# A change to a kernel

A Trainium2 kernel in raw Bass. Each change is traced through the code before it is run; then its result is given, and at the end why.

## The inputs

From the reference program:

~~~python
D_MODEL = 1024
BATCH = 1
SEQ = 1024
DEPTH = 1
DEC_BATCH = 8
DEC_SEQ = 8
PAST_LEN = 1024
PAGE_SIZE = 128
MIX_WIDTH = D_MODEL
LRU_WIDTH = MIX_WIDTH // 2
LRU_BLOCKS = 8
LRU_BLOCK = LRU_WIDTH // LRU_BLOCKS
CONV_WIDTH = 4
LRU_C = 8.0
ATTN_HEADS = 8
HEAD_DIM = (MIX_WIDTH - LRU_WIDTH) // ATTN_HEADS
KV_HEADS = 2
GROUP = ATTN_HEADS // KV_HEADS
WINDOW = 128
ROPE_THETA = 10000.0
N_MEM = 256
X_HEADS = 4
X_HEAD_DIM = D_MODEL // X_HEADS
D_FF = 2816
EPS = 1e-6
Q_WIDTH = ATTN_HEADS * HEAD_DIM
KV_WIDTH = KV_HEADS * HEAD_DIM
IN_COLS = 2 * LRU_WIDTH + Q_WIDTH + 2 * KV_WIDTH
kernel_name = 'hymba_rglru_swa_macaron_memxattn_step'
~~~

The reference program's inputs, by name, type and shape:

~~~text
x_prompt: float32 [1, 1024, 1024]
x_sample: float32 [8, 8, 1024]
mem_prompt: float32 [1, 256, 1024]
cache_mem_k: float32 [1, 8, 256, 4, 256]
cache_mem_v: float32 [1, 8, 256, 4, 256]
cache_swa_k: float32 [1, 8, 128, 2, 64]
cache_swa_v: float32 [1, 8, 128, 2, 64]
state_conv: float32 [1, 8, 3, 512]
state_lru_h: float32 [1, 8, 512]
g_ffn1: float32 [1, 1024]
w1_gate: float32 [1, 1024, 2816]
w1_up: float32 [1, 1024, 2816]
w1_down: float32 [1, 2816, 1024]
g_mix: float32 [1, 1024]
w_in: float32 [1, 1024, 1792]
conv_w: float32 [1, 4, 512]
conv_b: float32 [1, 512]
w_a: float32 [1, 8, 64, 64]
b_a: float32 [1, 512]
w_i: float32 [1, 8, 64, 64]
b_i: float32 [1, 512]
lam: float32 [1, 512]
sink: float32 [1, 8]
g_lru_out: float32 [1, 512]
g_attn_out: float32 [1, 512]
w_out: float32 [1, 1024, 1024]
g_xattn: float32 [1, 1024]
g_mem: float32 [1, 1024]
w_cq: float32 [1, 1024, 1024]
w_ck: float32 [1, 1024, 1024]
w_cv: float32 [1, 1024, 1024]
w_co: float32 [1, 1024, 1024]
g_ffn2: float32 [1, 1024]
w2_gate: float32 [1, 1024, 2816]
w2_up: float32 [1, 1024, 2816]
w2_down: float32 [1, 2816, 1024]
g_final: float32 [1024]
~~~

## The kernel

This version passes the check below. Parts that the changes do not touch are left out, as marked.

~~~python
from contextlib import ExitStack
import numpy as np
import concourse.bass as bass
from concourse import mybir
F32 = mybir.dt.float32
F32R = mybir.dt.float32r
ALU = mybir.AluOpType
ACT = mybir.ActivationFunctionType
AX_X = mybir.AxisListType.X
P = 128
D = 1024
KT = D // P
SEQ = 1024
NS, LS = 8, 8
TS = NS * LS
T = TS + SEQ
# ... lines 17 to 23 left out
WIN = 128
NB = SEQ // WIN
KVH = 2
GRP = NH // KVH
NM = 256
# ... lines 29 to 31 left out
IN_T = (2 * LRU + NH * HD + 2 * KVH * HD) // P
NEG = -1.0e30
CH = [(0, 364), (364, 362), (726, 362)]
NC = len(CH)
M_U, M_G, M_Q, M_K, M_V = 0, 4, 8, 12, 13
DOWN_BANKS = (6, 7, 0, 3, 1, 4, 2, 5)
COLS = {}
_n = 0
for _name, _w in [("g_ffn1", KT), ("g_mix", KT), ("g_xattn", KT), ("g_ffn2", KT), ("g_mem", KT), ("g_final", KT),
                  ("g_lru_out", LT), ("g_attn_out", LT), ("conv_w", 4 * LT), ("conv_b", LT), ("b_a", LT),
                  ("b_i", LT), ("lam", LT), ("sink", NH), ("sink_s", 4), ("h0", LT * NS), ("hist", LT * NS * 3)]:
    COLS[_name] = (_n, _w)
    _n += _w
NCST = _n
# ... lines 46 to 52 stand in the diff
SUM0 = {k: sum(1 if j == "mem" else NC for j in NORMS[:n]) for n, k in enumerate(NORMS)}
SPLIT0 = {k: n * NC * KT for n, k in enumerate(("ffn1", "mix", "cat", "xattn", "co", "ffn2"))}
def groups_before(pair):
    return max(base + (min(pair, b) - a) * each for a, b, base, each in GROUPS if pair > a) if pair else 0
class Steps:
    def __init__(self, eng, sem, base=0):
        self.eng, self.sem, self.base, self.n = eng, sem, base, 0
    def mark(self, ins):
        self.n += 1
        ins.then_inc(self.sem, 1)
        return self.base + self.n
    def done(self, ins):
        self.eng.wait_ge(self.sem, self.mark(ins))
def build(nc, t_in, t_out):
    ctx = ExitStack()
    with ctx:
        def sem(name):
            return ctx.enter_context(nc.semaphore(name))
        START = 16512
        LIMIT = 229344
        def at(name, shape, off, dt=F32):
            size = 4 * int(np.prod(shape[1:]))
            assert off % 32 == 0 and off + size <= LIMIT, (name, off, size)
            return nc.alloc_sbuf_tensor_at(name, shape, dt, offset=off)
        ROW = 4 * T
        X0 = START
        A0 = X0 + KT * ROW
        RS0 = A0 + 2 * KT * ROW
        W0 = RS0 + ROW
        C0 = W0 + 6 * 4096
        P0 = C0 + 928 + 512 + 576
        x = at("x", [P, KT, T], X0)
        act_hi = at("act_hi", [P, KT, T], A0, F32R)
        act_lo = at("act_lo", [P, KT, T], A0 + KT * ROW, F32R)
        rstd = at("rstd", [P, T], RS0)
# ... lines 88 to 93 stand in the diff
        small = at("small", [P, NSM], C0 + 1440)
        ACC0 = P0 + 68608
        lrup = at("lrup", [P, 8, LT], ACC0 + 2 * ROW)
        acc = at("acc", [P, T], ACC0)
        sq = at("sq", [P, T], ACC0 + ROW)
        ff_raw_up = at("ff_raw_up", [P, KT, P], P0)
        ff_raw_down = at("ff_raw_down", [P, KT, P], P0 + 4096)
# ... lines 101 to 108 left out
        mix = at("mix", [P, IN_T, T], P0)
# ... lines 110 to 112 left out
        bd = at("bd", [P, LT, 2, P], P0 + M_V * ROW)
        mem_kT = at("mem_kT", [P, KT, NM], P0 + M_G * ROW)
        mem_v = at("mem_v", [P, 2, D], P0 + M_G * ROW + 8192)
        mem_raw = at("mem_raw", [P, KT, NM], P0 + M_G * ROW + 8192)
        cur = [A0]
        def here(name, shape, dt=F32):
            tns = at(name, shape, cur[0], dt)
            cur[0] += -(-4 * int(np.prod(shape[1:])) // 32) * 32
            assert cur[0] <= RS0, name
            return tns
        rope_cos = here("rope_cos", [P, T])
        rope_sin = here("rope_sin", [P, T])
        masks = here("masks", [P, 2, 2 * WIN])
# ... lines 126 to 131 left out
        v_b = here("v_b", [P, WIN])
        v_n = [here(f"v_n{s}", [P, KVH * HD]) for s in range(2)]
        rot_q = here("rot_q", [P, GRP, WIN])
        rot_k = here("rot_k", [P, WIN])
        st8 = here("st8", [P, 8, NH])
        memn_hi = here("memn_hi", [P, KT, NM], F32R)
        memn_lo = here("memn_lo", [P, KT, NM], F32R)
# ... lines 139 to 163 left out
        ps = ctx.enter_context(nc.psum_tensor("ps", [P, 8, 512], F32))
# ... lines 165 to 167 left out
        def cd(name, j):
            return cst[:, bass.ds(j + COLS[name][0], 1)]
# ... lines 170 to 186 left out
        w_split = [sem(f"w_split{s}") for s in range(2)]
        w_mm = [sem(f"w_mm{s}") for s in range(2)]
# ... lines 189 to 203 left out
        lru_normed = sem("lru_normed")
        swa_tab = sem("swa_tab")
        rope_tab = sem("rope_tab")
        rot_mm, rope_done = sem("rot_mm"), sem("rope_done")
        sc_mm, sc_taken, nmax_done, exp_done, p_done = (
            sem("sc_mm"), sem("sc_taken"), sem("nmax_done"), sem("exp_done"), sem("p_done"))
        pt_mm, pt_ev = sem("pt_mm"), sem("pt_ev")
# ... lines 211 to 216 stand in the diff
        s_rot_mm, s_rope, s_sc_mm, s_nmax, s_exp, s_p = (
            sem("s_rot_mm"), sem("s_rope"), sem("s_sc_mm"), sem("s_nmax"), sem("s_exp"), sem("s_p"))
        s_pt_mm, s_pt_ev, s_pv_mm, s_o_ev = sem("s_pt_mm"), sem("s_pt_ev"), sem("s_pv_mm"), sem("s_o_ev")
        x_tab = sem("x_tab")
        ckv_in = [sem(f"ckv_in{s}") for s in range(2)]
        xq_st, x_sc_mm, x_nmax, x_exp, x_p = sem("xq_st"), sem("x_sc_mm"), sem("x_nmax"), sem("x_exp"), sem("x_p")
        x_pt_mm, x_pt_ev, x_pv_mm, x_o_ev, x_own = (
# ... lines 224 to 230 left out
        def _(sp):
            def load_gu(f, w, t, first=False):
                if not first:
# ... lines 234 to 236 left out
            def load_down(f, w, j, first=False):
                if not first:
# ... lines 239 to 241 left out
            def load_ffn(f, w):
                load_gu(f, w, 1)
                load_down(f, w, 0, first=True)
                load_gu(f, w, 2)
                load_gu(f, w, 3)
                with sp.Fori(1, FI - 1) as i:
# ... lines 248 to 251 left out
            def load_pairs(a, b):
                with sp.Fori(a, b) as p:
                    for s in range(2):
                        sp.wait_ge(w_split[s], p)
# ... lines 256 to 258 left out
            for c, (o, n) in enumerate(CH):
                sp.dma_start(x[:, :, o:o + n], t_in["x"][:, :, o:o + n]).then_inc(x_in[c], 16)
                if c == 0:
                    load_gu(f, t_in["w_ffn1"], 0, first=True)
# ... lines 263 to 269 left out
            load_pairs(1, PAIR_KV + 1)
            sp.wait_ge(w_mm[1], groups_before(PAIR_KV))
            for dst, src in ((rotm, "rotm"), (rope_cos, "cos"), (rope_sin, "sin"), (ident, "ident")):
                sp.dma_start(dst[:, :], t_in[src]).then_inc(rope_tab, 16)
            sp.dma_start(masks[:, :, :], t_in["masks"]).then_inc(swa_tab, 16)
# ... lines 275 to 280 left out
            load_pairs(PAIR_KV + 1, PAIR_CO)
            sp.wait_ge(w_mm[1], groups_before(PAIR_CO))
# ... lines 283 to 289 left out
            with sp.Fori(1, NS // 2) as i:
# ... lines 291 to 293 left out
            load_pairs(PAIR_CO + 1, PAIRS)
            f = ffn["ffn2"]
            sp.wait_ge(act_lo_done, SPLIT0["co"] + NC * KT)
            sp.wait_ge(w_split[0], PAIRS)
            sp.wait_ge(w_split[1], PAIRS)
            load_gu(f, t_in["w_ffn2"], 0, first=True)
            load_ffn(f, t_in["w_ffn2"])
        @block.gpsimd
        def _(pool):
            def split(raw, hi, lo, steps, last=None):
                one = ones[:, :].unsqueeze(1).to_broadcast([P, KT, P])
                steps.done(pool.tensor_tensor(hi[:, :, :], raw[:, :, :], one, ALU.mult))
                ins = pool.tensor_tensor(lo[:, :, :], raw[:, :, :], hi[:, :, :].bitcast(F32), ALU.subtract)
                steps.done(ins) if last is None else ins.then_inc(last, 1)
            def split_gu(f, t, s):
                pool.wait_ge(f["gu_in"], (t + 1) * 32)
                steps = Steps(pool, f["pool_own"], t * 3)
                split(w_raw[0], w_hi[s], w_lo[s], steps)
                split(ff_raw_up, up_hi[s], up_lo[s], steps, f["gu_split"])
            def split_down(f, j):
                pool.wait_ge(f["dn_in"], (j + 1) * 32)
                steps = Steps(pool, f["pool_dn"], j * 3)
                split(w_raw[1], dn_hi[0], dn_lo[0], steps)
                split(ff_raw_down, dn_hi[1], dn_lo[1], steps, f["dn_split"])
            def split_ffn(f):
# ... lines 319 to 323 left out
                with pool.Fori(1, FI - 1) as i:
# ... lines 325 to 332 left out
            def split_plain(s, p):
                pool.wait_ge(w_in[s], (p + 1) * 16)
                split(w_raw[s], w_hi[s], w_lo[s], Steps(pool, w_pool, p * 2 + s), w_split[s])
            f = ffn["ffn1"]
            pool.wait_ge(ones_set, 1)
            split_gu(f, 0, 0)
            split_ffn(f)
# ... lines 340 to 350 stand in the diff
            split_gu(f, 0, 0)
            pool.wait_ge(w_mm[1], groups_before(PAIRS))
            split_ffn(f)
        @block.tensor
        def _(pe):
            def three(out, pairs, first, last):
                ins = None
                for n, (wh, wl, ah, al) in enumerate(pairs):
                    end = last and n == len(pairs) - 1
                    pe.matmul(out, wh, ah, start=(first and n == 0), stop=False)
                    pe.matmul(out, wh, al, start=False, stop=False)
                    ins = pe.matmul(out, wl, ah, start=False, stop=end)
                return ins
            def product(out, wh, wl, c, feed):
                o, n = CH[c]
                for k in range(KT):
                    if feed:
                        pe.wait_ge(act_lo_done, SPLIT0[feed] + c * KT + k + 1)
                    ins = three(out, [(wh[:, k, :], wl[:, k, :], act_hi[:, k, o:o + n], act_lo[:, k, o:o + n])],
                                k == 0, k == KT - 1)
                return ins
# ... lines 372 to 378 left out
            def gu(f, t, s, feed=None, taken=None, norm=None):
                pe.wait_ge(f["gu_split"], t + 1)
                for c, (o, n) in enumerate(CH):
                    if taken:
                        taken(c)
                    product(ps[:, c, 0:n], w_hi[s], w_lo[s], c, feed).then_inc(f["gate_mm"], 1)
# ... lines 385 to 387 left out
            def down(f, j, t_before):
                pe.wait_ge(f["dn_split"], j + 1)
                for n_ in range(KT * NC):
# ... lines 391 to 398 left out
                    three(ps[:, bank, 0:n], [(dn_hi[s][:, m, :], dn_lo[s][:, m, :], hid_hi[s][:, o:o + n],
                                              hid_lo[s][:, o:o + n]) for s in range(2)], True, True)\
                        .then_inc(f["dn_mm"], 1)
            def ffn_layer(f, key, before):
# ... lines 403 to 415 left out
                with pe.Fori(1, FI) as i:
# ... lines 417 to 420 left out
            def tile(stage, p, s, n0, feed=None, norm=None):
                pe.wait_ge(w_split[s], p + 1)
                for c, (o, n) in enumerate(CH):
                    pe.wait_ge(g_ev[stage], n0 + c + 1)
                    ins = product(ps[:, 3 * s + c, 0:n], w_hi[s], w_lo[s], c, feed)
                    ins.then_inc(w_mm[s], 1)
                    if norm and c == 1:
                        sum_squares(norm, CH, KT)
            def plain(stage, pair0, pairs, feed, norm=None):
                tile(stage, pair0, 0, 0, feed=feed, norm=norm)
                tile(stage, pair0, 1, NC)
                with pe.Fori(1, pairs) as i:
                    for s in range(2):
                        tile(stage, i + pair0, s, i * (2 * NC) + s * NC)
            pe.wait_ge(ones_set, 1)
            ffn_layer(ffn["ffn1"], "ffn1", lambda: None)
            def lru_gates(ct):
                pe.wait_ge(conv_back, ct + 1)
                if ct == 0:
                    pe.wait_ge(bd_in, 16)
                    pe.wait_ge(ssq_ev, SUM0["mix"] + NC)
                for j in range(2 * NC):
# ... lines 443 to 446 left out
                    pe.matmul(ps[:, 6 + n_ % 2, 0:n], bd[:, ct, j // NC, :], mix[:, M_U + ct, o:o + n],
                              start=True, stop=True).then_inc(lru_mm, 1)
            plain("in", PAIR_IN, 4, "mix", norm="mix")
# ... lines 450 to 454 left out
            sum_squares("lru", CH, LT)
            pe.wait_ge(ssq_ev, SUM0["lru"] + NC)
            sum_squares("mem", [(0, NM)], 1)
            pe.wait_ge(ssq_ev, SUM0["mem"] + 1)
            pe.wait_ge(g_ev["in"], 6 + 3 * IN_T)
            pe.wait_ge(rope_tab, 64)
# ... lines 461 to 472 stand in the diff
                pe.wait_ge(rope_done, b + 1)
                pe.wait_ge(sc_taken, b + 1)
                for h in range(NH):
                    kv, g = divmod(h, GRP)
                    r = slice(kv * HD, kv * HD + HD)
                    for half in range(2):
                        k = k_r[1 - s] if half == 0 else k_r[s]
                        ins = pe.matmul(ps[:, h // 2, (h % 2) * 256 + half * WIN:(h % 2) * 256 + half * WIN + WIN],
# ... lines 481 to 487 stand in the diff
                pe.wait_ge(pt_ev, b * 2 + kv + 1)
                for g in range(GRP):
                    for half in range(2):
                        ins = pe.transpose(ps[:, 4 + half, g * WIN:(g + 1) * WIN],
# ... lines 492 to 550 stand in the diff
            pe.wait_ge(pt_ev, NB * 2 + 1)
            for b in range(NS):
                pe.transpose(ps[0:LS, 4 + b // 4, (b % 4) * P:(b % 4 + 1) * P], mix[:, M_V, b * LS:(b + 1) * LS],
                             ident[:, :]).then_inc(s_rot_mm, 1)
            pe.wait_ge(s_rope, 1)
            pe.wait_ge(sc_taken, NB + 1)
            for b in range(NS):
                for kv in range(KVH):
                    r = slice(kv * HD, kv * HD + HD)
                    q = qs_r[r, b, :, :]
                    out = ps[32 * (b % 4):32 * (b % 4) + 32, (b // 4) * 2 + kv, 0:WIN + LS]
                    pe.matmul(out[:, 0:WIN], q, kc_T[r, b, :], start=True, stop=True)
                    ins = pe.matmul(out[:, WIN:WIN + LS], q, ks_r[r, b * LS:(b + 1) * LS], start=True, stop=True)
            ins.then_inc(s_sc_mm, 1)
            pe.wait_ge(s_p, 1)
            for t in range(4):
                pe.transpose(ps[:, 2, t * P:(t + 1) * P], ss_m[:, t, 0:WIN], ident[:, :])
                ins = pe.transpose(ps[0:LS, 3, t * P:(t + 1) * P], ss_m[:, t, WIN:WIN + LS], ident[:, :])
            ins.then_inc(s_pt_mm, 1)
            pe.wait_ge(s_pt_ev, 3)
            for b in range(NS):
                for kv in range(KVH):
                    t, j = (b // 4) * 2 + kv, b % 4
                    r = slice(kv * HD, kv * HD + HD)
                    out = ps[r, 6, b * 32:(b + 1) * 32]
                    pe.matmul(out, v_c[:, b, r], pcs_T[:, t, 32 * j:32 * j + 32], start=True, stop=False)
                    ins = pe.matmul(out, vs_n[:, b, r], pns_T[:, t, 32 * j:32 * j + 32], start=False, stop=True)
            ins.then_inc(s_pv_mm, 1)
            sum_squares("attn", CH, LT)
            plain("out", PAIR_OUT, 4, "cat")
# ... lines 581 to 583 left out
            def x_scores(b, half, s):
                pe.wait_ge(xq_st, b + 1)
                pe.wait_ge(x_exp, b + 1)
                for h in range(XH):
                    for d in range(2):
                        pe.matmul(ps[:, h // 2, (h % 2) * NM:(h % 2 + 1) * NM], xq_b[:, 2 * h + d, :],
                                  mem_kT[:, 2 * h + d, :], start=(d == 0), stop=(d == 1))
                pe.wait_ge(ckv_in[s], half * 32 + 32)
                for h in range(XH):
                    for d in range(2):
                        ins = pe.matmul(ps[32 * h:32 * h + 32, 2, 0:NM], qs_b[:, 2 * h + d, :],
                                        ck_T[s][:, 2 * h + d, :], start=(d == 0), stop=(d == 1))
                ins.then_inc(x_sc_mm, 1)
            def x_turn(b, s):
# ... lines 598 to 600 left out
                for h in range(XH):
                    for mt in range(2):
                        pe.transpose(ps[:, 3 + mt, h * P:(h + 1) * P], xs_m[s][:, h, mt * P:(mt + 1) * P],
                                     x_id[:, :])
                for mt in range(2):
                    ins = pe.transpose(ps[:, 5, mt * P:(mt + 1) * P], ys_m[s][:, mt * P:(mt + 1) * P], x_id[:, :])
                ins.then_inc(x_pt_mm, 1)
            def x_weigh(b, s):
                pe.wait_ge(x_pt_ev, b + 2)
                for kt in range(KT):
                    for mt in range(2):
                        pe.matmul(ps[:, 6 + kt // 4, (kt % 4) * P:(kt % 4 + 1) * P],
                                  mem_v[:, mt, kt * P:(kt + 1) * P], xp_T[:, mt, kt // 2, :],
                                  start=(mt == 0), stop=(mt == 1))
                for kt in range(KT):
                    for mt in range(2):
                        h = kt // 2
                        ins = pe.matmul(ps[:, 5, 256 + kt * LS:256 + (kt + 1) * LS],
                                        cv_n[s][:, mt, kt * P:(kt + 1) * P], yp_T[:, mt, 32 * h:32 * h + LS],
                                        start=(mt == 0), stop=(mt == 1))
                ins.then_inc(x_pv_mm, 1)
            def x_step(b, half, s, more=True):
                if more:
# ... lines 624 to 627 left out
            with pe.Fori(0, NB // 2 - 1) as i:
                x_step(i * 2, i, 0)
                x_step(i * 2 + 1, i, 1)
            x_step(NB - 2, NB // 2 - 1, 0)
            x_step(NB - 1, NB // 2 - 1, 1, more=False)
# ... lines 633 to 636 left out
        def _(act):
            def squares(key, tiles, src, ready):
                for m in range(tiles):
                    square(key, m, src(m), ready)
            def square(key, m, src, ready):
                ready(m)
                if not (isinstance(m, int) and m == 0):
                    act.wait_ge(sq_used, m + SQ0[key])
                act.activation(sq[:, :], src, ACT.Square).then_inc(sq_done, 1)
# ... lines 646 to 648 left out
            def hi_parts(key, src, gain=None, ready=None):
                for c, (o, n) in enumerate(CH):
                    if ready:
                        ready(c)
                    for k in range(KT):
                        act.activation(act_hi[:, k, o:o + n], src(k)[:, o:o + n], ACT.Copy,
# ... lines 655 to 664 left out
            def ffn_layer(f, after):
                ffn_tile(f, 0, 0, None)
                ffn_tile(f, 1, 1, None)
                with act.Fori(1, FI) as i:
# ... lines 669 to 680 left out
            ffn_layer(ffn["ffn1"], "mix")
            hi_parts("mix", x_tile, "g_mix")
            rms("mix", T)
            for ct in range(LT):
                act.wait_ge(conv_done, ct + 1)
                act.activation(mix[:, M_U + ct, :], t_conv[:, :], ACT.Copy).then_inc(conv_back, 1)
# ... lines 687 to 715 left out
            act.activation(memn_hi[:, :, :], mem_raw[:, :, :], ACT.Copy).then_inc(memn_hi_done, 1)
# ... lines 717 to 722 left out
            def take_v(b, s):
                act.wait_ge(vt_mm, b + 1)
                act.activation(v_n[s][:, :], ps[:, 7, WIN:2 * WIN], ACT.Copy).then_inc(vt_ev, 1)
            def block_step(b, s, more=True):
                for kv in range(KVH):
                    act.wait_ge(pt_mm, b * 2 + kv + 1)
                    act.activation(p_T[:, :, kv * GRP:(kv + 1) * GRP, :], ps[:, 4:6, :], ACT.Copy)\
                       .then_inc(pt_ev, 1)
                if more:
                    exps(b + 1, 1 - s)
                    take_v(b + 1, 1 - s)
            act.sem_inc(pt_ev, 1)
# ... lines 735 to 740 left out
            act.wait_ge(rope_done, NB)
            act.wait_ge(vt_ev, NB)
# ... lines 743 to 770 left out
            act.dma_start(t_out["mem_k"], mem_kT[:, :, :]).then_inc(stored, 16)
            act.dma_start(t_out["mem_v"], mem_v[:, :, :]).then_inc(stored, 16)
# ... lines 773 to 780 left out
            act.wait_ge(w_mm[1], groups_before(PAIR_CQ))
# ... lines 782 to 796 left out
            act.sem_inc(x_exp, 1)
            act.sem_inc(x_pt_ev, 1)
# ... lines 799 to 804 left out
            act.wait_ge(x_pv_mm, NB)
            act.wait_ge(x_o_ev, 1 + NB)
            hi_parts("co", lambda k: xq[:, k, :])
            plain_squares("co", "ffn2")
            act.wait_ge(w_mm[1], groups_before(PAIRS))
# ... lines 810 to 819 left out
        def _(dve):
            own = Steps(dve, dve_own)
            def take_out(out, src):
                return dve.tensor_scalar(out, src, 1.0, None, ALU.mult)
# ... lines 824 to 839 left out
            def lo_parts(key, src, gain=None):
                for c, (o, n) in enumerate(CH):
                    for k in range(KT):
                        dve.wait_ge(act_hi_done, SPLIT0[key] + c * KT + k + 1)
                        hi = act_hi[:, k, o:o + n].bitcast(F32)
                        if gain:
                            ins = dve.scalar_tensor_tensor(out=act_lo[:, k, o:o + n], in0=src(k)[:, o:o + n],
                                                           scalar=c_(gain, k), in1=hi, op0=ALU.mult,
                                                           op1=ALU.subtract)
                        else:
                            ins = dve.tensor_tensor(act_lo[:, k, o:o + n], src(k)[:, o:o + n], hi, ALU.subtract)
                        ins.then_inc(act_lo_done, 1)
# ... lines 852 to 883 left out
            def ffn_layer(f, key, after):
                inverse_rms(key, D)
                dve.sem_inc(f["dn_ev"], 8)
# ... lines 887 to 906 left out
            def scaled_take(stage, s, p, dst):
                for c, (o, n) in enumerate(CH):
                    dve.wait_ge(w_mm[s], slot_groups(stage, p, c))
                    dve.tensor_tensor(dst[:, o:o + n], ps[:, 3 * s + c, 0:n], rstd[:, o:o + n], ALU.mult)\
                       .then_inc(g_ev[stage], 1)
            def slot_groups(stage, p, c):
                a, _, base, each = GROUPS[0] if stage == "in" else GROUPS[2]
                return p * each + (base - a * each + c + 1)
# ... lines 915 to 939 left out
            ffn_layer(ffn["ffn1"], "ffn1", "mix")
            lo_parts("mix", x_tile, "g_mix")
            dve.sem_inc(g_ev["in"], 6)
            inverse_rms("mix", D)
            def take_in(a, b):
                with dve.Fori(a, b) as p:
                    for s in range(2):
                        scaled_take("in", s, p, mix[:, bass.ds(p * 2 + s, 1), :].squeeze(1))
            take_in(0, 2)
            own.base, own.n = own.base + own.n, 0
            dve.wait_ge(g_ev["in"], 6 + 4 * NC)
            for ct in range(LT):
                u = mix[:, M_U + ct, :]
# ... lines 953 to 963 left out
                for d in (1, 2, 3):
# ... lines 965 to 967 left out
                    for n_, (to, src) in enumerate(parts):
                        ins = dve.scalar_tensor_tensor(out=to, in0=src, scalar=w, in1=to, op0=ALU.mult, op1=ALU.add)
                        if d == 3 and n_ == 2:
                            ins.then_inc(conv_done, 1)
                        else:
                            own.done(ins)
            take_in(2, 4)
            def lru_tile(ct):
                u, g = mix[:, M_U + ct, :], mix[:, M_G + ct, :]
# ... lines 977 to 1000 left out
            for m in range(8, IN_T):
                if m < 8 + LT:
                    lru_tile(m - 8)
                scaled_take("in", m % 2, m // 2, mix[:, m, :])
            def norm_tiles(first, gain, before):
                for ct in range(LT):
                    tile_ = mix[:, first + ct, :]
# ... lines 1008 to 1018 left out
            for k in range(KT):
                dve.scalar_tensor_tensor(out=mem_raw[:, k, :], in0=mem_raw[:, k, :], scalar=c_("g_mem", k),
                                         in1=rstd[:, 0:NM], op0=ALU.mult, op1=ALU.mult).then_inc(lru_normed, 1)
            dve.wait_ge(memn_hi_done, 1)
            dve.tensor_tensor(memn_lo[:, :, :], mem_raw[:, :, :], memn_hi[:, :, :].bitcast(F32), ALU.subtract)\
               .then_inc(memn_lo_done, 1)
            dve.memset(k_r[1][:, :], 0.0)
# ... lines 1026 to 1094 stand in the diff
            dve.tensor_tensor(rot_q[:, :, 0:TS], ps[:, 6, 0:256].rearrange("p (g w) -> p g w", g=GRP),
                              over(sin, GRP, TS), ALU.mult)
            dve.tensor_tensor(rot_k[:, 0:TS], ps[:, 6, 256:256 + TS], sin, ALU.mult)
            dve.tensor_tensor(q_r[:, :, 0:TS], mix[:, M_Q:M_Q + GRP, 0:TS], over(cos, GRP, TS), ALU.mult)
            own.done(dve.tensor_tensor(ks_r[:, :], mix[:, M_K, 0:TS], cos, ALU.mult))
            dve.tensor_tensor(qs_r[:, :, :, :].rearrange("p b g t -> p g b t"),
                              q_r[:, :, 0:TS].rearrange("p g (b t) -> p g b t", b=NS),
                              rot_q[:, :, 0:TS].rearrange("p g (b t) -> p g b t", b=NS), ALU.add)
            dve.tensor_tensor(ks_r[:, :], ks_r[:, :], rot_k[:, 0:TS], ALU.add).then_inc(s_rope, 1)
# ... lines 1104 to 1117 left out
            dve.tensor_copy(mix[:, M_Q:M_Q + GRP, 0:TS].rearrange("p g (b t) -> p g b t", b=NS),
# ... lines 1119 to 1124 left out
            def cat_tile(k):
                return mix[:, M_U + k, :] if k < LT else mix[:, M_Q + k - LT, :]
            lo_parts("cat", cat_tile)
            def plain_residual(stage, pair0, key):
                def take(m, p, s):
                    to = x[:, m, :] if isinstance(m, int) else x[:, bass.ds(m, 1), :].squeeze(1)
                    for c, (o, n) in enumerate(CH):
                        dve.wait_ge(w_mm[s], slot_groups(stage, p, c))
                        dve.tensor_tensor(to[:, o:o + n], ps[:, 3 * s + c, 0:n], to[:, o:o + n], ALU.add)\
                           .then_inc(g_ev[stage], 1)
                    add_square(key, m)
                dve.sem_inc(g_ev[stage], 6)
                for s in range(2):
                    take(s, pair0, s)
                with dve.Fori(1, KT // 2) as i:
                    for s in range(2):
                        take(i * 2 + s, i + pair0, s)
                dve.wait_ge(g_ev[stage], 6 + NC * KT)
            plain_residual("out", PAIR_OUT, "xattn")
            lo_parts("xattn", x_tile, "g_xattn")
            dve.sem_inc(g_ev["cq"], 6)
            inverse_rms("xattn", D)
            with dve.Fori(0, KT // 2) as i:
                for s in range(2):
                    scaled_take("cq", s, i + PAIR_CQ, xq[:, bass.ds(i * 2 + s, 1), :].squeeze(1))
            dve.wait_ge(g_ev["cq"], 6 + NC * KT)
            def xcol(b):
                return bass.ds(b * P + TS, P)
            def x_stage(b):
                dve.tensor_copy(qs_b[:, :, :], xq[:, :, bass.ds(b * LS, 32)])
                dve.tensor_copy(xq_b[:, :, :], xq[:, :, xcol(b)]).then_inc(xq_st, 1)
            def x_soft(b, s, steps):
                dve.wait_ge(x_sc_mm, b + 1)
                steps.mark(dve.tensor_reduce(xst[:, s, 0, :], ps[:, 0:2, :].rearrange("p a (h w) -> p (a h) w", w=NM),
                                             AX_X, ALU.max))
                steps.done(dve.tensor_reduce(yst[:, 4 * s:4 * s + 1], ps[:, 2, 0:NM], AX_X, ALU.max))
# ... lines 1161 to 1163 left out
            def x_norm(b, s, steps):
                dve.wait_ge(x_exp, b + 2)
                steps.mark(dve.reciprocal(xst[:, s, 3, :], xst[:, s, 2, :]))
                steps.done(dve.reciprocal(yst[:, 4 * s + 3:4 * s + 4], yst[:, 4 * s + 2:4 * s + 3]))
# ... lines 1168 to 1171 left out
            X_STEPS = 4
            def x_take(b):
                dve.wait_ge(x_pv_mm, b + 1)
                take_out(xq[:, :, xcol(b)], ps[:, 6:8, :].rearrange("p a (k w) -> p (a k) w", w=P))
                dve.tensor_copy(xq[:, :, bass.ds(b * LS, LS)],
                                ps[:, 5, 256:256 + TS].rearrange("p (k w) -> p k w", w=LS)).then_inc(x_o_ev, 1)
            def x_step(b, s, more=True, stage=True):
                if more:
                    steps = Steps(dve, x_own, (b + 1) * X_STEPS)
                    x_soft(b + 1, 1 - s, steps)
                    if stage:
                        x_stage(b + 2)
                    x_norm(b + 1, 1 - s, steps)
                x_take(b)
            dve.sem_inc(x_o_ev, 1)
            x_stage(0)
            first = Steps(dve, x_own, 0)
            x_soft(0, 0, first)
            x_stage(1)
            x_norm(0, 0, first)
            with dve.Fori(0, NB // 2 - 1) as i:
                x_step(i * 2, 0)
                x_step(i * 2 + 1, 1)
            x_step(NB - 2, 0, stage=False)
            x_step(NB - 1, 1, more=False)
            dve.wait_ge(x_o_ev, 1 + NB)
# ... lines 1198 to 1205 left out
_OUTS = {
    "y": (P, KT, T), "mem_k": (P, KT, NM), "mem_v": (P, 2, D), "k_prompt": (P, WIN), "v_prompt": (P, KVH * HD),
    "k_sample": (P, NS, WIN), "v_sample": (WIN, NS, KVH * HD), "small": (P, NSM),
}
def tables():
    half = HD // 2
    inv = (10000.0 ** (-np.arange(half) / half)).astype(np.float32)
    pos = np.concatenate([np.tile(1024 + np.arange(LS), NS), np.arange(SEQ)]).astype(np.float32)
    ang = np.tile(inv, P // half)[:, None] * pos[None, :]
    rot = np.zeros((P, P), np.float32)
    for m in range(P):
        if m % HD < half:
            rot[m + half, m] = -1.0
        else:
            rot[m - half, m] = 1.0
    i, j = np.arange(WIN)[:, None], np.arange(2 * WIN)[None, :]
    band = np.where((j > i) & (j <= i + WIN), 0.0, NEG).astype(np.float32)
    start = np.where(j >= WIN, band, np.float32(NEG))
    masks = np.stack([start, band], axis=1)
    tok, key = (np.arange(P) % LS)[:, None], np.arange(WIN + LS)[None, :]
    mask_s = np.where((key > tok) & (key <= tok + WIN), 0.0, NEG).astype(np.float32)
    return {"cos": np.cos(ang).astype(np.float32), "sin": np.sin(ang).astype(np.float32), "rotm": rot,
            "ident": np.eye(P, dtype=np.float32), "masks": np.ascontiguousarray(masks), "mask_s": mask_s}
def kernel(**inputs):
    import concourse.bacc as bacc
    from concourse.bass_utils import run_bass_kernel_spmd
    a = {k: np.asarray(v) for k, v in inputs.items()}
    def per_tile(v):
        return v.reshape(-1, P).T
    def lhs_tiles(w):
        k, m = w.shape
        return w.reshape(k // P, P, m // P, P).transpose(2, 1, 0, 3)
    heads = [kv * GRP + g for g in range(GRP) for kv in range(KVH)]
    perm = np.concatenate([np.arange(h * HD, (h + 1) * HD) for h in heads])
    w_in = a["w_in"][0]
# ... lines 1241 to 1247 stand in the diff
    def ffn_weights(n):
        return np.stack([lhs_tiles(a[f"w{n}_gate"][0]), lhs_tiles(a[f"w{n}_up"][0]),
                         a[f"w{n}_down"][0].reshape(FT, P, KT, P)], axis=1)
    tokens = np.concatenate([a["x_sample"].reshape(TS, D), a["x_prompt"][0]])
    def feature_major(v):
        return v.T.reshape(-1, P, v.shape[0]).transpose(1, 0, 2)
    bd = np.zeros((P, LT, 2, P), np.float32)
    nb = LRU // 8
    for g in range(8):
        r = slice((g % 2) * nb, (g % 2 + 1) * nb)
# ... lines 1258 to 1260 left out
    sink_s = np.tile(np.repeat(sink.reshape(KVH, GRP).T, LS, axis=0), (4, 2))
    parts = {
# ... lines 1263 to 1266 left out
        "conv_w": np.concatenate([per_tile(a["conv_w"][0, j]) for j in range(4)], axis=1),
        "sink": np.tile(sink, (P, 1)),
        "sink_s": sink_s,
        "h0": a["state_lru_h"][0].T.reshape(LT, P, NS).transpose(1, 0, 2).reshape(P, LT * NS),
        "hist": a["state_conv"][0].transpose(2, 0, 1).reshape(LT, P, NS, 3).transpose(1, 0, 2, 3)
        .reshape(P, LT * NS * 3),
    }
    host = {
        "x": feature_major(tokens),
        "cst": np.concatenate([parts[k] for k in COLS], axis=1),
        "w_ffn1": ffn_weights(1), "w_ffn2": ffn_weights(2), "w_plain": plain, "bd": bd,
        "mem": feature_major(a["mem_prompt"][0]),
        "kc": a["cache_swa_k"][0].transpose(2, 3, 0, 1).reshape(P, NS, WIN),
        "vc": a["cache_swa_v"][0].transpose(1, 0, 2, 3).reshape(WIN, NS, KVH * HD),
        "ck": a["cache_mem_k"][0].reshape(NS, NM, KT, P).transpose(0, 3, 2, 1),
        "cv": a["cache_mem_v"][0].reshape(NS, 2, P, D).transpose(0, 2, 1, 3),
        **tables(),
    }
    host = {k: np.ascontiguousarray(v) for k, v in host.items()}
# ... lines 1286 to 1291 left out
    y = o["y"].transpose(2, 1, 0).reshape(T, D)
    small = o["small"]
    conv_p = small[:, SM_CP:SM_CS].reshape(P, LT, 3).transpose(2, 1, 0).reshape(1, 1, 3, LRU)
    conv_s = small[:, SM_CS:SM_HP].reshape(P, LT, NS, 3).transpose(2, 3, 1, 0).reshape(1, NS, 3, LRU)
    h_p = small[:, SM_HP:SM_HS].T.reshape(1, 1, LRU)
    h_s = small[:, SM_HS:].reshape(P, LT, NS).transpose(2, 1, 0).reshape(1, NS, LRU)
    return (
        y[TS:].reshape(1, SEQ, D), y[:TS].reshape(NS, LS, D),
        o["mem_k"].transpose(2, 1, 0).reshape(1, 1, NM, XH, XD),
        o["mem_v"].transpose(1, 0, 2).reshape(1, 1, NM, XH, XD),
        o["k_prompt"].T.reshape(1, 1, WIN, KVH, HD), o["v_prompt"].reshape(1, 1, WIN, KVH, HD),
        conv_p, h_p,
        o["k_sample"].transpose(1, 2, 0).reshape(1, NS, WIN, KVH, HD),
        o["v_sample"].transpose(1, 0, 2).reshape(1, NS, WIN, KVH, HD),
        conv_s, h_s,
    )
~~~

## The check

Each version is built for the chip and then run in the instruction-level simulator with its race detector on. The run must end, and the outputs must be finite and agree with the reference within bounds. A version can fail by a data race, a semaphore race, a deadlock, NaN or inf, wrong values, a read of memory that it has not written, or a refusal by the build. The simulator fills memory that was never written with NaN and refuses most reads of bytes that still belong to an earlier tile. The race detector takes semaphore waits and drains, with what follows from them, as order. Queue order serves between TensorE's matmuls and transposes, except in the row-tile case below; on another engine it does not order a compute instruction's write after an earlier compute instruction's read, whatever the distance. It also counts as data races, when nothing orders them, two engines on one PSUM bank and 32-partition quadrant, reads included; two matmuls from different row tiles of one tiling mode into one bank and quadrant; and two Pool instructions in which different Q7 cores both read or both write the same 16 partitions, the cores being counted from each operand's start partition. A wait on an engine's compute instruction covers its earlier compute instructions. Most reads of SBUF or PSUM bytes last written under another tensor's name are refused, padding included.

## Change 1, to the kernel above

~~~diff
--- before.py
+++ after.py
@@ -46,7 +46,7 @@
 SM_CP, SM_CS, SM_HP, SM_HS = 0, LT * 3, LT * 3 + LT * NS * 3, LT * 3 + LT * NS * 3 + LT
 NSM = SM_HS + LT * NS
 PAIR_IN, PAIR_KV, PAIR_OUT, PAIR_CQ, PAIR_CO, PAIRS = 0, 7, 15, 19, 23, 27
-GROUPS = [(PAIR_IN, PAIR_KV, 0, NC), (PAIR_KV, PAIR_OUT, 7 * NC, 1), (PAIR_OUT, PAIRS, 7 * NC + 8, NC)]
+GROUPS = [(PAIR_IN, PAIR_KV, 0, NC), (PAIR_KV, PAIR_OUT, 7 * NC, 0), (PAIR_OUT, PAIRS, 7 * NC, NC)]
 NORMS = ("ffn1", "mix", "lru", "mem", "attn", "xattn", "ffn2", "final")
 _TILES = {"lru": LT, "mem": 1, "attn": LT}
 SQ0 = {k: sum(_TILES.get(j, KT) for j in NORMS[:n]) for n, k in enumerate(NORMS)}
@@ -88,6 +88,8 @@
         w_raw = [at(f"w_raw{s}", [P, KT, P], W0 + s * 4096) for s in range(2)]
         w_hi = [at(f"w_hi{s}", [P, KT, P], W0 + 8192 + s * 4096, F32R) for s in range(2)]
         w_lo = [at(f"w_lo{s}", [P, KT, P], W0 + 16384 + s * 4096, F32R) for s in range(2)]
+        w_hi2 = at("w_hi2", [P, 2, KT, P], W0 + 8192, F32R)
+        w_lo2 = at("w_lo2", [P, 2, KT, P], W0 + 16384, F32R)
         assert NCST * 4 <= 928 and NSM * 4 <= 576
         cst = at("cst", [P, NCST], C0)
         ones = at("ones", [P, P], C0 + 928)
@@ -211,6 +213,7 @@
         vt_mm, vt_ev = sem("vt_mm"), sem("vt_ev")
         pv_mm, o_ev = sem("pv_mm"), sem("o_ev")
         kv_ev = sem("kv_ev")
+        rot_ev, v_st, mem_mm = sem("rot_ev"), sem("v_st"), sem("mem_mm")
         swa_own = sem("swa_own")
         mem_in = sem("mem_in")
         kvc_in = sem("kvc_in")
@@ -340,11 +343,26 @@
             for s in range(2):
                 pool.wait_ge(f["up_mm"], (FT - 1 + s) * NC)
                 split_plain(s, 0)
-            for pair0, pair1, base, each in GROUPS:
-                with pool.Fori(max(pair0, 1), pair1) as p:
+            def split_pairs(first, last, pair0, base):
+                with pool.Fori(first, last) as p:
                     for s in range(2):
-                        pool.wait_ge(w_mm[s], p * each + (base - pair0 * each))
+                        pool.wait_ge(w_mm[s], p * NC + (base - pair0 * NC))
                         split_plain(s, p)
+            split_pairs(1, PAIR_KV + 1, PAIR_IN, 0)
+            for s in range(2):
+                pool.wait_ge(mem_mm, 1 + s)
+                split_plain(s, PAIR_KV + 1)
+            with pool.Fori(1, NB // 2) as i:
+                for s in range(2):
+                    pool.wait_ge(mem_mm, i * 4)
+                    split_plain(s, i * 2 + PAIR_KV)
+                for s in range(2):
+                    pool.wait_ge(mem_mm, i * 4 + (1 + s))
+                    split_plain(s, i * 2 + (PAIR_KV + 1))
+            for s in range(2):
+                pool.wait_ge(mem_mm, 2 * NB)
+                split_plain(s, PAIR_OUT)
+            split_pairs(PAIR_OUT + 1, PAIRS, PAIR_OUT, 7 * NC)
             f = ffn["ffn2"]
             pool.wait_ge(w_mm[0], groups_before(PAIRS))
             pool.wait_ge(stored, 16 * 9)
@@ -461,12 +479,13 @@
             def blk(b):
                 return bass.ds(b * WIN + TS, WIN)
             def rotate(b):
-                if not isinstance(b, int) or b > 0:
-                    pe.wait_ge(o_ev, b)
+                if not (isinstance(b, int) and b == 0):
+                    pe.wait_ge(rot_ev, b)
+                if not isinstance(b, int) or b > 1:
+                    pe.wait_ge(o_ev, b - 1)
+                    pe.wait_ge(vt_ev, b - 1)
+                    pe.wait_ge(kv_ev, b * 2 - 3)
                 pe.matmul(ps[:, 6, :], rotm[:, :], mix[:, M_Q:M_Q + GRP, blk(b)], start=True, stop=True)
-                if not isinstance(b, int) or b > 0:
-                    pe.wait_ge(vt_ev, b)
-                    pe.wait_ge(kv_ev, b * 2 - 1)
                 pe.matmul(ps[:, 7, 0:WIN], rotm[:, :], mix[:, M_K, blk(b)], start=True, stop=True)\
                   .then_inc(rot_mm, 1)
             def scores(b, s):
@@ -481,7 +500,7 @@
                                         q_r[r, g, :], k[r, :], start=True, stop=True)
                 ins.then_inc(sc_mm, 1)
             def turn_v(b):
-                pe.wait_ge(rope_done, b + 1)
+                pe.wait_ge(v_st, b + 1)
                 pe.wait_ge(kv_ev, b * 2 + 1)
                 pe.transpose(ps[:, 7, WIN:2 * WIN], v_b[:, :], ident[:, :]).then_inc(vt_mm, 1)
             def turn_p(b, s, kv):
@@ -492,59 +511,57 @@
                                            s_m[s][:, kv * GRP + g, half * WIN:(half + 1) * WIN], ident[:, :])
                 ins.then_inc(pt_mm, 1)
             def weigh(b, s, kv):
+                pe.wait_ge(pt_ev, b * 2 + kv + 2)
                 for half in range(2):
                     v = v_n[1 - s] if half == 0 else v_n[s]
                     ins = pe.matmul(ps[kv * HD:(kv + 1) * HD, 6, :], v[:, kv * HD:(kv + 1) * HD],
                                     p_T[:, half, kv * GRP:(kv + 1) * GRP, :], start=(half == 0), stop=(half == 1))
                 return ins
-            def memory_tile(b, s):
-                pe.wait_ge(w_split[s], b + (PAIR_KV + 1))
-                pe.wait_ge(kv_ev, b * 2 + s + 1)
-                if s == 0:
-                    pe.wait_ge(vt_ev, b + 1)
-                for mt in range(1 if s == 0 else 2):
-                    for k in range(KT):
-                        if s == 0:
-                            out = ps[:, 7, 256:512]
-                            ins = three(out, [(w_hi[0][:, k, :], w_lo[0][:, k, :], memn_hi[:, k, :],
-                                               memn_lo[:, k, :])], k == 0, k == KT - 1)
-                        else:
-                            r = slice(mt * P, (mt + 1) * P)
-                            out = ps[:, 7, 256 + mt * P:256 + (mt + 1) * P]
-                            ins = three(out, [(memn_hi[:, k, r], memn_lo[:, k, r], w_hi[1][:, k, :],
-                                               w_lo[1][:, k, :])], k == 0, k == KT - 1)
-                ins.then_inc(w_mm[s], 1)
-            def block_step(b, s, more=True):
+            def memory_tile(b, s, j):
+                for slot in ((j,) if s == 0 else (0, 1)):
+                    pe.wait_ge(w_split[slot], b + (PAIR_KV + 1))
+                pe.wait_ge(kv_ev, b * 2 + j + 1)
+                out = ps[:, 7, 256:512]
+                for k in range(KT):
+                    if s == 0:
+                        ins = three(out, [(w_hi[j][:, k, :], w_lo[j][:, k, :], memn_hi[:, k, :],
+                                           memn_lo[:, k, :])], k == 0, k == KT - 1)
+                    else:
+                        r = slice(j * P, (j + 1) * P)
+                        ins = three(out, [(memn_hi[:, k, r], memn_lo[:, k, r], w_hi2[:, :, k, :],
+                                           w_lo2[:, :, k, :])], k == 0, k == KT - 1)
+                ins.then_inc(mem_mm, 1)
+            def block_step(b, s, more=True, rot=True):
                 if more:
-                    rotate(b + 1)
+                    scores(b + 1, 1 - s)
                 pe.wait_ge(p_done, b + 1)
                 turn_p(b, s, 0)
-                if more:
-                    pe.wait_ge(rope_done, b + 2)
-                memory_tile(b, 0)
+                if rot:
+                    rotate(b + 2)
                 turn_p(b, s, 1)
-                if more:
-                    scores(b + 1, 1 - s)
-                if not more:
-                    pe.wait_ge(o_ev, b + 1)
-                pe.wait_ge(pt_ev, b * 2 + 2)
+                pe.wait_ge(vt_ev, b + 1)
+                if rot:
+                    pe.wait_ge(rot_ev, b + 3)
+                else:
+                    pe.wait_ge(o_ev, b)
+                memory_tile(b, s, 0)
                 weigh(b, s, 0)
-                memory_tile(b, 1)
-                pe.wait_ge(pt_ev, b * 2 + 3)
+                memory_tile(b, s, 1)
                 weigh(b, s, 1).then_inc(pv_mm, 1)
                 if more:
                     turn_v(b + 1)
             rotate(0)
             scores(0, 0)
             turn_v(0)
+            rotate(1)
             pe.wait_ge(memn_lo_done, 1)
             with pe.Fori(0, NB // 2 - 1) as i:
                 block_step(i * 2, 0)
                 block_step(i * 2 + 1, 1)
-            block_step(NB - 2, 0)
-            block_step(NB - 1, 1, more=False)
+            block_step(NB - 2, 0, rot=False)
+            block_step(NB - 1, 1, more=False, rot=False)
             pe.wait_ge(kvc_in, 48)
-            pe.wait_ge(o_ev, NB + 1)
+            pe.wait_ge(o_ev, NB)
             pe.matmul(ps[:, 6, 0:GRP * TS], rotm[:, :], mix[:, M_Q:M_Q + GRP, 0:TS], start=True, stop=True)
             pe.matmul(ps[:, 6, 256:256 + TS], rotm[:, :], mix[:, M_K, 0:TS], start=True, stop=True)\
               .then_inc(s_rot_mm, 1)
@@ -1026,69 +1043,87 @@
             own.done(dve.memset(v_n[1][:, :], 0.0))
             own.done(dve.tensor_scalar(st8[:, 7, :], c_("sink", 0, NH), HD ** 0.5, None, ALU.mult))
             dve.sem_inc(sc_taken, 1)
-            dve.sem_inc(o_ev, 1)
             dve.sem_inc(kv_ev, 1)
             dve.wait_ge(rope_tab, 64)
             def blk(b):
                 return bass.ds(b * WIN + TS, WIN)
             def over(ap, n, w):
                 return ap.unsqueeze(1).to_broadcast([P, n, w])
-            SWA_STEPS = 13
-            def rope(b, s, steps):
-                cos, sin = rope_cos[:, blk(b)], rope_sin[:, blk(b)]
+            def rope_read(b):
+                sin = rope_sin[:, blk(b)]
                 dve.wait_ge(rot_mm, b + 1)
-                if not (isinstance(b, int) and b == 0):
-                    dve.wait_ge(sc_mm, b)
-                    dve.wait_ge(vt_mm, b)
                 dve.tensor_tensor(rot_q[:, :, :], ps[:, 6, :].rearrange("p (g w) -> p g w", g=GRP),
                                   over(sin, GRP, WIN), ALU.mult)
-                steps.mark(dve.tensor_tensor(rot_k[:, :], ps[:, 7, 0:WIN], sin, ALU.mult))
+                dve.tensor_tensor(rot_k[:, :], ps[:, 7, 0:WIN], sin, ALU.mult).then_inc(rot_ev, 1)
+            def rope(b, s, steps):
+                cos = rope_cos[:, blk(b)]
                 dve.tensor_tensor(q_r[:, :, :], mix[:, M_Q:M_Q + GRP, blk(b)], over(cos, GRP, WIN), ALU.mult)
-                dve.tensor_copy(v_b[:, :], mix[:, M_V, blk(b)])
                 steps.done(dve.tensor_tensor(k_r[s][:, :], mix[:, M_K, blk(b)], cos, ALU.mult))
+                dve.wait_ge(rot_ev, b + 1)
                 dve.tensor_tensor(q_r[:, :, :], q_r[:, :, :], rot_q[:, :, :], ALU.add)
                 dve.tensor_tensor(k_r[s][:, :], k_r[s][:, :], rot_k[:, :], ALU.add).then_inc(rope_done, 1)
-            def softmax(b, s, steps, mask):
+            def add_mask(b, s, mask):
                 dve.wait_ge(sc_mm, b + 1)
                 dve.tensor_tensor(s_m[s][:, :, :], ps[:, 0:4, :].rearrange("p a (h w) -> p (a h) w", w=2 * WIN),
                                   over(mask, NH, 2 * WIN), ALU.add).then_inc(sc_taken, 1)
+            def maxima(b, s, steps):
                 dve.wait_ge(sc_taken, b + 2)
                 steps.done(dve.tensor_reduce(st8[:, 0, :], s_m[s][:, :, :], AX_X, ALU.max))
                 steps.done(dve.tensor_tensor(st8[:, 0, :], st8[:, 0, :], st8[:, 7, :], ALU.max))
                 steps.done(dve.tensor_scalar(st8[:, 1, :], st8[:, 0, :], -(HD ** -0.5), None, ALU.mult))
                 dve.tensor_tensor(st8[:, 2, :], st8[:, 1, :], c_("sink", 0, NH), ALU.add).then_inc(nmax_done, 1)
+            def probabilities(b, s, steps):
                 dve.wait_ge(exp_done, b + 1)
                 steps.done(dve.tensor_tensor(st8[:, 5, :], st8[:, 3, :], st8[:, 4, :], ALU.add))
                 steps.done(dve.reciprocal(st8[:, 6, :], st8[:, 5, :]))
                 dve.tensor_tensor(s_m[s][:, :, :], s_m[s][:, :, :],
                                   st8[:, 6, :].unsqueeze(2).to_broadcast([P, NH, 2 * WIN]), ALU.mult)\
                    .then_inc(p_done, 1)
-            STEPS_A_BLOCK = 7
-            def block_step(b, s, mask, more=True):
-                steps = Steps(dve, swa_own, (b + 1) * STEPS_A_BLOCK)
+            def stage_v(b):
+                if not (isinstance(b, int) and b == 0):
+                    dve.wait_ge(vt_mm, b)
+                take_out(v_b[:, :], mix[:, M_V, blk(b)]).then_inc(v_st, 1)
+            ROPE_STEPS, SWA_STEPS = 1, 5
+            def block_step(b, s, more=True, rot=True):
+                steps = Steps(dve, swa_own, b * (ROPE_STEPS + SWA_STEPS) + (2 * ROPE_STEPS + SWA_STEPS))
                 if more:
-                    rope(b + 1, 1 - s, steps)
-                dve.wait_ge(w_mm[0], b + (groups_before(PAIR_KV) + 1))
-                take_out(mem_kT[:, bass.ds(b, 1), :].squeeze(1), ps[:, 7, 256:512]).then_inc(kv_ev, 1)
+                    add_mask(b + 1, 1 - s, masks[:, 1, :])
+                if rot:
+                    rope_read(b + 2)
                 if more:
-                    softmax(b + 1, 1 - s, steps, mask)
-                    assert steps.n == STEPS_A_BLOCK
-                dve.wait_ge(w_mm[1], b + (groups_before(PAIR_KV) + 1))
-                take_out(mem_v[:, :, bass.ds(b * P, P)], ps[:, 7, 256:512].rearrange("p (m d) -> p m d", m=2))\
-                   .then_inc(kv_ev, 1)
+                    maxima(b + 1, 1 - s, steps)
+                if rot:
+                    rope(b + 2, s, steps)
+                if more:
+                    stage_v(b + 1)
+                for j in range(2):
+                    dve.wait_ge(mem_mm, b * 2 + j + 1)
+                    if s == 0:
+                        to, src = mem_kT[:, bass.ds(b + j, 1), :].squeeze(1), ps[:, 7, 256:512]
+                    else:
+                        to, src = mem_v[:, j, bass.ds(b * P - P, 2 * P)], ps[:, 7, 256:512]
+                    take_out(to, src).then_inc(kv_ev, 1)
+                if more:
+                    probabilities(b + 1, 1 - s, steps)
+                    assert steps.n == SWA_STEPS + (ROPE_STEPS if rot else 0)
                 dve.wait_ge(pv_mm, b + 1)
                 take_out(mix[:, M_Q:M_Q + GRP, blk(b)], ps[:, 6, :].rearrange("p (g w) -> p g w", g=GRP))\
-                   .then_inc(o_ev, 1)
+                    .then_inc(o_ev, 1)
             first = Steps(dve, swa_own, 0)
+            rope_read(0)
             rope(0, 0, first)
+            stage_v(0)
             dve.wait_ge(swa_tab, 16)
-            softmax(0, 0, first, masks[:, 0, :])
-            band = masks[:, 1, :]
+            add_mask(0, 0, masks[:, 0, :])
+            maxima(0, 0, first)
+            rope_read(1)
+            rope(1, 1, first)
+            probabilities(0, 0, first)
             with dve.Fori(0, NB // 2 - 1) as i:
-                block_step(i * 2, 0, band)
-                block_step(i * 2 + 1, 1, band)
-            block_step(NB - 2, 0, band)
-            block_step(NB - 1, 1, None, more=False)
+                block_step(i * 2, 0)
+                block_step(i * 2 + 1, 1)
+            block_step(NB - 2, 0, rot=False)
+            block_step(NB - 1, 1, more=False, rot=False)
             own.base, own.n = own.base + own.n, 0
             dve.wait_ge(s_rot_mm, 1)
             cos, sin = rope_cos[:, 0:TS], rope_sin[:, 0:TS]
@@ -1241,7 +1276,8 @@
     q0 = 2 * LRU
     w_in = np.concatenate([w_in[:, :q0], w_in[:, q0:q0 + NH * HD][:, perm], w_in[:, q0 + NH * HD:]], axis=1)
     w_out = np.concatenate([a["w_out"][0][:LRU], a["w_out"][0][LRU:][perm]], axis=0)
-    kv_tiles = np.stack([lhs_tiles(a["w_ck"][0]), lhs_tiles(a["w_cv"][0])], axis=1).reshape(2 * KT, P, KT, P)
+    kv_tiles = np.stack([lhs_tiles(a[w][0]).reshape(KT // 2, 2, P, KT, P) for w in ("w_ck", "w_cv")], axis=1)
+    kv_tiles = kv_tiles.reshape(2 * KT, P, KT, P)
     plain = np.concatenate([lhs_tiles(w_in), kv_tiles, lhs_tiles(w_out), lhs_tiles(a["w_cq"][0]),
                             lhs_tiles(a["w_co"][0])])
     plain = plain.reshape(PAIRS, 2, P, KT, P).transpose(1, 0, 2, 3, 4)
~~~

### Trace

1. The diff, hunk by hunk.
   - `GROUPS`: the middle range's `each` becomes 0, and the third base becomes 7*NC = 21.
   - `w_hi2`, `w_lo2`: new names over the bytes of `w_hi[0..1]` and `w_lo[0..1]`.
   - Semaphores: `rot_ev`, `v_st`, `mem_mm` are added.
   - Pool: split waits in the memory section move from `w_mm` to `mem_mm`.
   - PE `rotate`: new waits on `rot_ev`, `o_ev`, `vt_ev`, `kv_ev`; banks 6 and 7.
   - PE `turn_v` waits on `v_st`; `weigh` takes over the `pt_ev` wait; `memory_tile` runs by phase (s = 0 keys, s = 1 values); `block_step` is reordered with `rotate(b + 2)`; `rotate(1)` joins the prologue; the final `o_ev` wait becomes NB.
   - DVE: `sem_inc(o_ev, 1)` is removed, `rope` is split, `softmax` is split in three, `stage_v` is added.
   - Host: the K/V tiles are reordered in pairs.

2. `GROUPS`. For pair 7, `groups_before` gives 7*3 = 21. For pair 15 it gives max(21, 21 + 0) = 21, and for PAIR_CQ = 19 it gives 21 + 4*3 = 33. `w_mm` no longer rises in the memory section, so these agree. `slot_groups("out", 15, 0)` = 15*3 + (21 - 45 + 1) = 22, the first count after 21. The counts hold.

3. Host order against phases. The stack has shape (4, 2, 2, P, KT, P): two key tiles, two value tiles, and so on. Pair 7 holds key tiles 0 and 1, and pair 8 holds value tiles 0 and 1. Block 0 (s = 0) uses pair `b + 7 + ...`: `w_split[slot] >= b + (PAIR_KV + 1)` is 8 at b = 0, meaning pairs 0 to 7 are split. Key tile b + j goes to `mem_kT`. Block 1 writes `mem_v[:, j, 0:256]`. The mapping is right.

4. Pool waits. `split_pairs(1, 8, 0, 0)` splits pairs 1 to 7. Pair 8 waits on `mem_mm` 1 for slot 0 and 2 for slot 1, after block 0's tiles. At i = 1, pair 9 waits on 4, after both value tiles of block 1; pair 10 waits on 5 and 6. Pair 15 waits on 16 = 2*NB. All are reached if PE advances through the blocks.

5. Do the new weight names read what was written? Pool writes through `split(w_raw[s], w_hi[s], w_lo[s], ...)`. PE reads `w_hi2[:, :, k, :]` and `w_lo2[:, :, k, :]` in blocks with s = 1. No printed line writes under the name `w_hi2`, and a matmul's read of bytes last written under another name is refused. This is a fault if PE reaches block 1.

6. PE prologue. `rotate(0)` has no wait and gives `rot_mm` = 1. DVE `rope_read(0)` makes `rot_ev` = 1, and `rope(0, 0, first)` makes `rope_done` = 1. `scores(0, 0)` needs `rope_done` 1 and `sc_taken` 1, the latter from `sem_inc`. `turn_v(0)` needs `v_st` 1 and `kv_ev` 1, both given. `rotate(1)` needs `rot_ev` 1 and skips the second group of waits. DVE's `rope_read(1)` gets `rot_mm` 2. Every wait is met.

7. Is bank 7 guarded at `rotate(1)`? ACT's `take_v` reads `ps[:, 7, WIN:2 * WIN]` after `vt_mm` and raises `vt_ev`. `rotate(1)` writes `ps[:, 7, 0:WIN]` directly after `turn_v(0)` with no wait on `vt_ev`; the removed code waited `vt_ev >= b`. The Trainium skill's page on PSUM says two engines in one bank and quadrant collide even at disjoint columns. Printed waits do not order this pair. The ACT lines that make the call for block 0 are left out, so its exact place is not visible. The exposure remains.

8. PE block 0, where `block_step(i * 2, 0)` runs with i = 0. `scores(1, 1)` needs `rope_done` 2, given by `rope(1, 1, first)`, and `sc_taken` 2, given by `add_mask(0)`. `p_done` 1 comes from `probabilities(0, 0, first)`. `turn_p(0, 0, 0)` can run. Then comes `rotate(b + 2)`, with argument 2.

9. The waits inside `rotate(2)`. The argument is a loop expression, so both groups are issued. `rot_ev >= 2` is met by `rope_read(1)`. `o_ev >= b - 1` is `o_ev >= 1`. `vt_ev >= 1` is `take_v(0)`, and `kv_ev >= 2*2 - 3 = 1` is the initial increment.

10. Who raises `o_ev` to 1? The line `dve.sem_inc(o_ev, 1)` is removed. The remaining printed increment is the end of DVE `block_step`: `dve.wait_ge(pv_mm, b + 1)`, then `take_out(mix[:, M_Q:M_Q + GRP, blk(b)], ...)` with `.then_inc(o_ev, 1)`. For block 0 it needs `pv_mm >= 1`. That comes from `weigh(b, s, 1).then_inc(pv_mm, 1)` in PE's block 0, after `rotate(2)` in the same instruction stream.

11. Could a different base for `o_ev` be intended? The other readers say no. The `else` branch waits `o_ev >= b` in block b, the number of earlier blocks, and the tail waits `o_ev >= NB` where the old code waited NB + 1. Both count from zero. With that base, argument b + 2 in block b asks for b + 1 evacuations, one that includes block b itself.

12. Does another engine break the ring? DVE in block 0 passes `add_mask(1)` on `sc_mm` 2, then stops in `rope_read(2)` at `rot_mm >= 3`, which only `rotate(2)` raises. DVE does not even reach its `pv_mm` wait. PE is held at `o_ev >= 1`. ACT supplies `pt_ev` and `vt_ev`, and no printed ACT line raises `o_ev`. Pool waits at `mem_mm >= 1`, which follows on PE. No printed increment frees PE.

13. Other places. `v_b` is written after `vt_mm >= b`, so its earlier transpose has finished. `weigh(0, 0, 0)` waits `pt_ev >= 2`, made of the initial 1 plus the first copy. In block 6 the DVE counts are `steps.n` = 5 without rope and 6 with it, which match the assertion. The mid-loop base 6b + 7 agrees: at b = 0 the prologue made 1 + 5 + 1 = 7 marks (rope, four softmax steps of `maxima`, two of `probabilities`). The printed `maxima` makes 3 marks and `probabilities` 2, so 1 + 3 + 1 + 2 = 7; the "four" in this step is corrected to three.

14. Weighing. The alias read of step 5 lies in block 1, behind the stop. The bank 7 exposure of step 7 lies earlier, but partly rests on unprinted ACT lines. The ring of steps 9 to 12 closes on every schedule: PE waits for an evacuation whose own matmul it has yet to issue. The forecast is a hang in block 0, with a bank 7 race report as the main alternative.

Verdict before the run: it deadlocks (chance of passing: 2 in 100).

### Result

The version failed with a data race.

~~~text
PsumBankConflict: PSUM bank conflict (core 0): Activation READ(ps) and the earlier PE WRITE(ps) both use PSUM bank 7, partitions 0-31, and nothing orders them: the earlier instruction is PE instruction #5815 and engine Activation is only synchronized with PE instructions through #5813.
Prior Instruction I-2801 :  PE Matmult out=[dt.float32@ps_set+3584:[[4096, 128], [1, 128]]] in=[dt.float32@mix_83_set+13248:[[15232, 128], [1, 128]], dt.float32@rotm_95_set:[[128, 128], [1, 128]]] start_tensor_calc=True stop_tensor_calc=True tile_size=(128, 128) tile_position=(0, 0)  update:S[rot_mm]++1
Current Instruction I-6082 : ACT Activation wait:S[vt_mm]>=1 out=[dt.float32@v_n0_103_set:[[128, 128], [1, 128]]] in=[dt.float32@ps_set+3712:[[4096, 128], [1, 128]], 0, 1, 0] func=ActivationFunctionType.Copy  update:S[vt_ev]++1
~~~

## Trying a fix

Step 7: PE #5815 is `rotate(1)`'s K matmul; Activation, ordered only through #5813 (`turn_v(0)`), still reads bank 7. `vt_ev` 1 must precede it. Steps 9 to 12's `o_ev` ring needs its priming back, with both later counts raised; step 5's aliases need one tensor name.

~~~diff
--- before.py
+++ after.py
@@ -87,8 +87,8 @@
         rstd = at("rstd", [P, T], RS0)
         w_raw = [at(f"w_raw{s}", [P, KT, P], W0 + s * 4096) for s in range(2)]
-        w_hi = [at(f"w_hi{s}", [P, KT, P], W0 + 8192 + s * 4096, F32R) for s in range(2)]
-        w_lo = [at(f"w_lo{s}", [P, KT, P], W0 + 16384 + s * 4096, F32R) for s in range(2)]
         w_hi2 = at("w_hi2", [P, 2, KT, P], W0 + 8192, F32R)
         w_lo2 = at("w_lo2", [P, 2, KT, P], W0 + 16384, F32R)
+        w_hi = [w_hi2[:, s, :, :] for s in range(2)]
+        w_lo = [w_lo2[:, s, :, :] for s in range(2)]
         assert NCST * 4 <= 928 and NSM * 4 <= 576
         cst = at("cst", [P, NCST], C0)
@@ -544,5 +544,5 @@
                     pe.wait_ge(rot_ev, b + 3)
                 else:
-                    pe.wait_ge(o_ev, b)
+                    pe.wait_ge(o_ev, b + 1)
                 memory_tile(b, s, 0)
                 weigh(b, s, 0)
@@ -554,4 +554,5 @@
             scores(0, 0)
             turn_v(0)
+            pe.wait_ge(vt_ev, 1)
             rotate(1)
             pe.wait_ge(memn_lo_done, 1)
@@ -562,5 +563,5 @@
             block_step(NB - 1, 1, more=False, rot=False)
             pe.wait_ge(kvc_in, 48)
-            pe.wait_ge(o_ev, NB)
+            pe.wait_ge(o_ev, NB + 1)
             pe.matmul(ps[:, 6, 0:GRP * TS], rotm[:, :], mix[:, M_Q:M_Q + GRP, 0:TS], start=True, stop=True)
             pe.matmul(ps[:, 6, 256:256 + TS], rotm[:, :], mix[:, M_K, 0:TS], start=True, stop=True)\
@@ -1044,4 +1045,5 @@
             own.done(dve.tensor_scalar(st8[:, 7, :], c_("sink", 0, NH), HD ** 0.5, None, ALU.mult))
             dve.sem_inc(sc_taken, 1)
+            dve.sem_inc(o_ev, 1)
             dve.sem_inc(kv_ev, 1)
             dve.wait_ge(rope_tab, 64)
~~~

`rotate(1)` now follows the V copy; `maxima(0, 0, first)` precedes `rope_read(1)`, so Activation likely reaches that copy without a ring. With the priming, `rotate(b + 2)` asks for exactly b evacuations, and the `else` and tail counts match. Pool and PE share the names `w_hi2` and `w_lo2`. The remaining risks are indexing those views by `[:, k, :]` and a left-out Activation wait; passing is likely. Chance of passing: 80 in 100.

The patched version passed the check.

The run confirms that the patched version passes as a whole, though not on a chip. It does not show that the `o_ev` hunks or the shared weight views are needed, as no run tested them alone. The patch cures the race. It gives up the overlap of `rotate(1)` with the block 0 V copy, and holds the bank 6 matmul too, where only the bank 7 one needs the wait. That Activation reaches the copy was a guess at left-out lines, which the pass bears out.

## Why change 1 failed

The rule that decides is in the message and on the Trainium skill's PSUM page: PE writing and ACT reading one bank and quadrant collide even at disjoint columns. Before the change, `pe.wait_ge(vt_ev, b)` stood ahead of the K matmul in `rotate` for every b > 0. A chip would be harmed when the accesses overlap, with `PSUM_COLLISION` and mostly wrong data in the read.

The trace in hindsight. Step 7 found the race: "with no wait on `vt_ev`". Step 14 then discounted it because it "partly rests on unprinted ACT lines". That was weak ground: the printed body waits `vt_mm >= b + 1` and reads bank 7, and step 9 already relied on that read by naming `take_v(0)` as what raises `vt_ev`. The message shows that no left-out ACT line orders the pair.

Step 14 also stated that the race lies earlier, yet put the hang above it, and its forecast of a hang was false. `rotate(1)` is issued before the loop, so PE reaches the conflict before it stops in `rotate(2)`.

The hang of steps 9 to 12 is a second fault by the printed counts, but no run showed it: the run of the change reported the race instead. The patched version restores `dve.sem_inc(o_ev, 1)` and moves the other waits to `b + 1` and `NB + 1`. The alias of step 5, also never reported by a run, is gone too: `w_hi` and `w_lo` become views of `w_hi2` and `w_lo2`.

To carry over. When a matmul is moved, into a pipeline's prologue or elsewhere, check every other engine that reads or writes its PSUM bank and quadrant, at other columns too, and whether waits order the two accesses. Between two faults, compare where in the instruction streams each is reached.
